# A change to a kernel

A Trainium2 kernel in raw Bass. Each change is traced through the code before it is run; then its result is given, and at the end why.

## The inputs

From the reference program:

~~~python
D_MODEL = 2048
BATCH = 1
SEQ = 256
DEPTH = 1
MIX_WIDTH = D_MODEL
DIFF_WIDTH = MIX_WIDTH // 2
MLA_WIDTH = MIX_WIDTH - DIFF_WIDTH
DH_DIFF = 64
DV_DIFF = 2 * DH_DIFF
H_DIFF = DIFF_WIDTH // DV_DIFF
QK_NOPE = 128
QK_ROPE = 64
QK_HEAD = QK_NOPE + QK_ROPE
V_MLA = 128
H_MLA = MLA_WIDTH // V_MLA
Q_LORA = 512
KV_LORA = 256
ROPE_THETA = 10000.0
D_FF = ((8 * D_MODEL + 3 * 256 - 1) // (3 * 256)) * 256
REL_BUCKETS = 32
REL_MAX_DIST = 128
Q_BLOCK = 128
EPS = 1e-6
Q_DIFF_COLS = H_DIFF * 2 * DH_DIFF
K_DIFF_COLS = H_DIFF * 2 * DH_DIFF
V_DIFF_COLS = H_DIFF * DV_DIFF
IN_COLS = Q_DIFF_COLS + K_DIFF_COLS + V_DIFF_COLS + Q_LORA + KV_LORA + QK_ROPE
N_MEM = 256
BRANCH_W = 1024
N_BRANCH = 3
CHUNK = 128
SG_GROUPS = 8
SG_GROUP_W = BRANCH_W // SG_GROUPS
SSM_GROUP_W = 16
SSM_GROUPS = BRANCH_W // SSM_GROUP_W
SSM_STATE = 64
XA_HEADS = 4
XA_HEAD_DIM = BRANCH_W // XA_HEADS
N_IN = 7 * BRANCH_W + N_BRANCH * D_MODEL
DT_MIN = 1e-3
DT_MAX = 1e-1
EIG_CLIP = 1e-4
def setup_inputs(seed=0):
    out = dict(first_inputs(seed))
    for name, value in second_inputs(seed + 1).items():
        if name != "x":
            out[name + "_2"] = value
    return out
def setup_inputs(seed=0):
    import zlib
    import numpy as np
    out = dict(_drawn_inputs(seed))
    spreads = {}
    factors = {'g_norm1': 8.0,
     'g_q_diff': 8.0,
     'g_k_diff': 8.0,
     'lambda_vecs': 8.0,
     'g_subln': 23.774,
     'g_q_a': 8.0,
     'g_kv_a': 8.0,
     'g_q_mla': 8.0,
     'g_k_mla': 8.0,
     'g_norm2': 7.068,
     'mem_norm_g_2': 41.711,
     'sg_ln_g_2': 42.456,
     'sg_ln_b_2': 64.0,
     'ssm_a_re_2': 64.0,
     'ssm_a_im_2': 26.352,
     'ssm_log_dt_2': 27.616,
     'ssm_b_re_2': 35.032,
     'ssm_b_im_2': 37.008,
     'ssm_c_re_2': 36.416,
     'ssm_c_im_2': 37.72,
     'glu_w_2': 27.0,
     'glu_b_2': 64.0,
     'pre_norm_g_2': 4.963,
     'post_norm_g_2': 8.0,
     'sg_w_2': 2.723,
     'sg_b_2': 8.0,
     'ssm_d_2': 8.0}
    for name, (base, spread) in spreads.items():
        noise = np.random.default_rng([zlib.crc32(name.encode()), seed]).standard_normal(out[name].shape)
        drawn = base * np.exp(spread * noise) if base else spread * noise
        out[name] = __import__('jax').numpy.asarray(drawn.astype(out[name].dtype))
    for name, factor in factors.items():
        out[name] = (out[name] * factor).astype(out[name].dtype)
    return out
~~~

## The kernel

This version passes the check below. Parts that the changes do not touch are left out, as marked.

~~~python
from contextlib import ExitStack, contextmanager
import numpy as np
import concourse.bass as bass
from concourse import mybir
F32 = mybir.dt.float32
F32R = mybir.dt.float32r
ALU = mybir.AluOpType
ACT = mybir.ActivationFunctionType
AXX = mybir.AxisListType.X
P = 128
SEQ = 256
TT = SEQ // P
D = 2048
KD = D // P
W = 512
# ... lines 16 to 39 left out
ROW_DMAS = len(ROWS) - len(WIDE_ROWS) + 2
SMALL_DMAS = 8
S0 = "gggg"
S1 = "gagagaga"
A4 = "aaaa"
A8 = "aaaaaaaa"
C_Q = ("gaga", "gaga", "gg")
IN_ORDER = (6, 7, 0, 1, 2, 3, 4, 5)
G8 = "gggggggg"
B2 = "bbg" * 8
B7 = "gbgbgbgbgbgbgbg"
B6 = "gbgbgbgbgbgbgg"
D_EVEN = "gbgbgbgbgbgbgbgb"
D_FIRST = "ggggggggbbbbbbbb"
D_LATE = "ggggbbgbbgbbgbbg"
RING_AGAIN = (8, 9)
BY_RING = 7
QUARTERS = 4
TAU = 64
PHASE_BLOCKS = SEQ // TAU
# ... lines 60 to 71 left out
class Place:
    SERIES = ("raw", "ring", "fold", "unit", "block", "chunk", "ada", "head", "norm", "tanh", "high", "link")
    def __init__(self, engine, name, link):
        self.engine, self.name, self.sem = engine, name, link
        self.n = dict.fromkeys(self.SERIES, 0)
        self.i, self.per = None, {}
    def at(self, series, ahead=0):
        v = self.n[series] + ahead
        return v if self.i is None or not self.per.get(series) else self.i * self.per[series] + v
# ... lines 81 to 98 left out
        before = dict(self.n)
# ... lines 100 to 108 left out
def build(nc, t, out):
    ctx = ExitStack()
    with ctx:
        def sb(name, shape, dt=F32, stack=ctx):
            return stack.enter_context(nc.sbuf_tensor(name, shape, dt))
# ... lines 114 to 118 left out
        x_hi = sb("x_hi", [P, KD, SEQ], F32R)
        x_lo = sb("x_lo", [P, KD, SEQ], F32R)
# ... lines 121 to 169 left out
        with ExitStack() as ph:
# ... lines 171 to 177 left out
            c_hi = sb("c_hi", [P, 6, SEQ], F32R, stack=ph)
# ... lines 179 to 237 left out
        psum = ctx.enter_context(nc.psum_tensor("psum", [P, 8, W], F32))
# ... lines 239 to 248 left out
        ada_summed, ada_taken = sem("ada_summed"), sem("ada_taken")
# ... lines 250 to 261 left out
        head_staged, head_turned, head_taken, head_scored = (sem("head_" + n) for n in ("staged", "turned", "taken", "scored"))
        head_max, head_exp, head_mixed, head_wT, head_wT_taken = (sem("head_" + n) for n in ("max", "exp", "mixed", "wT", "wT_taken"))
        head_out, head_scaled, head_oT, head_high, head_done = (sem("head_" + n) for n in ("out", "scaled", "oT", "high", "done"))
# ... lines 265 to 286 left out
        def _(sp):
            pl = Place(sp, "sp", None)
            views = {n: rows_view(t[n]) for n in (
                "w_ada", "w_in", "w_q_b", "w_kv_b", "w_out", "w_gate", "w_up", "w_down", "xa_wk", "xa_wv",
                "w_in_2", "glu_w", "w_branch", "w_out_2")}
            def walk(name, k, c, width=W):
                while True:
                    yield name, k, c, width
                    k += 2
            def load(seg, src=None):
                for kind in seg:
                    k, c = pl.n["fold"] % KD, pl.n["fold"] // KD * AW
                    if kind == "b":
                        s = pl.slot("ring", RING)
                        sp.wait_ge(ring_used, pl.at("ring", 1))
                        sp.dma_start(ring[:, s, :], views["w_ada"][:, k, c:c + AW]).then_inc(ring_landed[s], 16)
                        pl.step("ring")
                        pl.step("fold")
                        continue
                    s = pl.slot("raw", SLOTS)
                    sp.wait_ge(raw_used, pl.at("raw", 1))
                    if kind == "a":
                        sp.dma_start(raw[:, s, :, :].rearrange("p a n -> p (a n)"),
                                     views["w_ada"][:, k, c:c + AW]).then_inc(landed[s], 16)
                        pl.step("fold")
                    else:
                        name, k, c, width = next(src)
                        sp.dma_start(raw[:, s, :, 0:width], views[name][:, k:k + 2, bass.ds(c, width)]).then_inc(landed[s], 16)
                    pl.step("raw")
# ... lines 316 to 323 left out
            load("bbbbgggg", ahead)
            load("b" * KD)
            for m in range(3):
                load(B2, ahead)
            load(G8 + G8, ahead)
            for b in range(1, 7):
                load(B7, ahead)
            load("gbgbgg", ahead)
            load(A4)
            for b in range(3):
                load(C_Q[b], walk("w_q_b", 0, b * W, W))
            for b in range(4):
                load("g", walk("w_kv_b", 0, b * W, W))
            load(A8)
            for b in range(4):
                if b == 0:
                    load(D_FIRST[:8], walk("w_out", 0, 0, W))
                    sp.wait_ge(head_done, 2 + 16)
                    load(D_FIRST[8:])
                    continue
                load(D_LATE if b == 2 else D_EVEN, walk("w_out", 0, b * W, W))
            for b in range(4):
                load(S1 + S1, walk("w_gate", 0, b * W, W))
                load(S0 + S0, walk("w_up", 0, b * W, W))
            with pl.loop("ffn", 2, raw=16) as i:
                load(S0 + S0, walk("w_gate", 0, (i + 4) * W, W))
                load(S0 + S0, walk("w_up", 0, (i + 4) * W, W))
            with pl.loop("down", 2, raw=24) as i:
                load("g" * 12, walk("w_down", 0, i * 2 * W, W))
                load("g" * 12, walk("w_down", 0, i * 2 * W + W, W))
            with pl.loop("ffn2", 5, raw=16) as i:
                load(S0 + S0, walk("w_gate", 0, (i + 6) * W, W))
                load(S0 + S0, walk("w_up", 0, (i + 6) * W, W))
            with pl.loop("down2", 2, raw=20) as i:
                load("g" * 10, walk("w_down", 24, i * 2 * W, W))
                load("g" * 10, walk("w_down", 24, i * 2 * W + W, W))
            for part in (3, 1, 0, 2, 5, 4, 6):
                for b in range(2):
                    load(S0 + S0, walk("w_in_2", 0, part * BW + b * W, W))
            for b in range(4):
                load(S0 + S0, walk("w_in_2", 0, 7 * BW + b * W, W))
                load(S0, walk("w_branch", 0, b * W, W))
            with pl.loop("branch2", 4, raw=12) as i:
                load(S0 + S0, walk("w_in_2", 0, i * W + (7 * BW + 2 * D), W))
                load(S0, walk("w_branch", 16, i * W, W))
            for b in range(2):
                load(S0, walk("glu_w", 0, b * W, W))
            with pl.loop("branch1", 4, raw=12) as i:
                load(S0 + S0, walk("w_in_2", 0, i * W + (7 * BW + D), W))
                load(S0, walk("w_branch", 8, i * W, W))
            with pl.loop("w_out_2", 2, raw=16) as i:
                load(S0 + S0, walk("w_out_2", 0, i * 2 * W, W))
                load(S0 + S0, walk("w_out_2", 0, i * 2 * W + W, W))
# ... lines 377 to 382 left out
        def _(pe):
# ... lines 384 to 390 left out
            pe.sem_inc(ada_taken, 1)
            pe.sem_inc(head_done, 2)
            pe.sem_inc(tanh_used, 1)
            def turn(srcs, rows=P):
                bank = 4 + pl.slot("chunk", 2)
                pe.wait_ge(chunks_taken, pl.at("chunk", 1))
                for j, src in enumerate(srcs):
                    r = src.shape[0]
                    last = pe.transpose(psum[0:src.shape[1], bank, j * P:j * P + r], src, ident[0:r, 0:r])
# ... lines 400 to 411 left out
            def begin(hi, lo, tile, units, width=W):
                state.update(hi=hi, lo=lo, tile=tile, u=0, units=units, width=width)
            def multiply(seg):
                for kind in seg:
                    if kind != "g":
                        pl.step("fold")
                        pl.step("ring" if kind == "b" else "raw")
                        continue
                    pl.step("raw")
                    b, u, units, width = pl.slot("block", 2), state["u"], state["units"], state["width"]
                    if u == 0:
                        pe.wait_ge(pair_taken[b], pl.at("block", 0) // 2 + 1 if pl.i is None else taken_value(b))
                    pe.wait_ge(raw_used, pl.at("raw", SLOTS))
                    s = pl.slot("unit", SLOTS)
                    for a in range(TT):
                        for kk in range(2):
                            k = state["tile"] + 2 * u + kk
                            cut = slice(a * P, (a + 1) * P)
                            for n, (x, w) in enumerate(((state["hi"], w_hi), (state["lo"], w_hi), (state["hi"], w_lo))):
                                last = pe.matmul(pair(b)[:, a, 0:width], x[:, k, cut], w[:, s, kk, 0:width],
                                                 start=(u == 0 and kk == 0 and n == 0),
                                                 stop=(u == units - 1 and kk == 1 and n == 2))
                    last.then_inc(units_multiplied, 1)
                    pl.step("unit")
                    state["u"] += 1
                    if state["u"] == units:
                        pl.step("block")
            def taken_value(b):
                return pl.i * (pl.per["block"] // 2) + (pl.n["block"] // 2 + 1)
            def sum_ada():
                g = pl.n["ada"]
                if g < BY_RING:
                    pe.wait_ge(ring_used, RING + KD * (g + 1))
                elif g in RING_AGAIN:
                    pe.wait_ge(ring_used, RING + KD * (g + 1 - RING_AGAIN[0] + BY_RING))
                else:
                    pe.wait_ge(raw_used, pl.at("raw", SLOTS))
                pe.wait_ge(ada_taken, pl.at("ada", 1))
                at = sums_of(g)
                if g // 2 in (2, 5):
                    for j in range(2):
                        last = pe.matmul(psum[:, 6 + j, :], ones[:, :], at[:, j * W:(j + 1) * W], start=True, stop=True)
                else:
                    for j in range(8):
                        last = pe.matmul(psum[:, 6, j:j + 1], at[:, j * P:(j + 1) * P], ones[:, 0:1], start=True, stop=True)
                last.then_inc(ada_summed, 1)
                pl.step("ada")
            def turn_and_multiply(x, kinds, ready=None):
                before = pl.n["chunk"]
                operand_ready()
                pe.wait_ge(ada_taken, pl.at("ada", 1))
# ... lines 463 to 475 left out
                begin(x_hi, x_lo, 0, 8)
                for u in range(8):
                    pe.wait_ge(chunks_taken, 2 + before + u + 1)
                    multiply(kinds[u] if isinstance(kinds, list) else kinds)
# ... lines 480 to 490 left out
            multiply("b" * KD)
            pe.wait_ge(mem_scaled, 2)
            turn_all(m_tok, KD)
            sum_ada()
            operand_ready()
            for m in range(3):
                begin(x_hi, x_lo, 0, 8)
                multiply(B2)
                sum_ada()
# ... lines 500 to 507 left out
            begin(x_hi, x_lo, 0, 8)
            multiply(G8)
# ... lines 510 to 517 left out
            for n in range(1, 8):
                begin(x_hi, x_lo, 0, 8, in_width(IN_ORDER[n]))
                seg = B7 if n < 7 else B6
                multiply(seg[:8])
                if n == 4:
                    turn_latent(4, 2)
                multiply(seg[8:])
                if n == 3:
                    turn_latent(0, 4)
                if n in (3, 5, 7):
                    sum_ada()
# ... lines 529 to 542 left out
                last.then_inc(head_out, 1)
            def turn_out(s, scaled, h, bank):
                pe.wait_ge(head_scaled, h)
# ... lines 546 to 551 stand in the diff
                    for j in range(4):
                        last = pe.transpose(psum[:, 4 * s, j * P:(j + 1) * P], staged[:, s, j, :], ident[:, :])
# ... lines 554 to 563 stand in the diff
                        for a in range(TT):
                            last = pe.matmul(psum[:, 4 * s + 1 + c, a * SEQ:(a + 1) * SEQ], stT[half, s, 0, a * P:(a + 1) * P],
# ... lines 566 to 577 stand in the diff
                begin(c_hi, c_lo, 0, 2)
                multiply(C_Q[0])
            multiply(A4)
# ... lines 581 to 587 left out
            for i in range(HD // 2):
# ... lines 589 to 591 left out
                elif i == HD // 2 - 1:
# ... lines 593 to 597 left out
            pe.wait_ge(head_done, pl.at("head", 0))
            for b in range(1, 3):
                begin(c_hi, c_lo, 0, 2)
                multiply(C_Q[b])
            for b in range(4):
                begin(c_hi, c_lo, 4, 1)
                multiply("g")
            banks_free()
            def turn_mla(ahead):
                for s in range(2):
                    pe.wait_ge(head_staged, pl.at("head", ahead + s + 1))
                    for j in range(4):
                        pe.transpose(psum[:, 4 * s, j * P:(j + 1) * P], staged[:, s, j, :], ident[:, :])
                    for j in range(4):
                        last = pe.transpose(psum[0:64, 4 * s + 3, j * P:(j + 1) * P],
                                            staged[:, s, 4 + j // 2, (j % 2) * 64:(j % 2) * 64 + 64], ident[:, :])
# ... lines 614 to 634 stand in the diff
                pe.wait_ge(head_exp, pl.at("head", 2))
                multiply(A8)
                begin(x_hi, x_lo, 0, 8)
                multiply("gg")
            turn_mla(0)
            score_mla(0)
            turn_mla(2)
            score_mla(2)
            for i in range(HD // 2):
                weigh_mla(i)
                if i < HD // 2 - 2:
                    turn_mla(4)
                elif i == HD // 2 - 1:
                    first_out()
                turn_out_mla()
                if i < HD // 2 - 2:
                    score_mla(4)
                pl.step("head", 2)
            multiply("gg")
            sum_ada()
            multiply("ggg")
            pe.wait_ge(head_done, pl.at("head", 0))
            multiply(D_FIRST[7:])
            for b in range(1, 4):
                begin(x_hi, x_lo, 0, 8)
                multiply(D_LATE if b == 2 else D_EVEN)
                if b % 2:
                    sum_ada()
            def turn_hidden(n):
                pe.wait_ge(hidden_set, n)
                turn_all(hid, 4)
            def ffn_body(seg, n=None, last=False):
                begin(x_hi, x_lo, 0, 8)
                multiply(seg)
                multiply(seg)
                if n is not None:
                    turn_hidden(n)
                if last:
                    sum_ada()
                begin(x_hi, x_lo, 0, 8)
                multiply(S0 + S0)
            turn_and_multiply(xn, "ga", lambda u: pe.wait_ge(xn_set, 2 if u < 2 else 4))
            begin(x_hi, x_lo, 0, 8)
            multiply(S0 + S0)
# ... lines 679 to 682 left out
            begin(f_hi, f_lo, 0, 12)
            multiply("gg")
            turn_hidden(6)
            multiply(G8)
            operand_ready()
            multiply("gg")
            for b in range(1, 4):
                begin(f_hi, f_lo, 0, 12)
                multiply("g" * 12)
# ... lines 692 to 701 left out
            def turned_tile(name, srcs):
                to = tile(name)
                for j, src in enumerate(srcs):
                    last = pe.transpose(to[:, j * P:(j + 1) * P], src, ident[:, :])
# ... lines 706 to 708 left out
            def up_to(u):
                while pl.n["unit"] - first < u:
                    at = pl.n["unit"] - first
                    if at < 0:
                        if (at + DOWN2) % 10 == 0:
                            begin(f_hi, f_lo, 0, 10)
                    elif at >= F_END:
                        if (at - F_END) % 8 == 0:
                            begin(m_hi, m_lo, 0, 8)
                    elif at < XG_END:
                        if at % 8 == 0:
                            begin(x_hi, x_lo, 0, 8)
                    elif BR2_END <= at < GLU_END:
                        if at % 4 == 0:
                            begin(yb_hi, yb_lo, 0, 4)
                    else:
                        c = (at - (XG_END if at < BR2_END else GLU_END)) % 12
                        if c == 0:
                            begin(x_hi, x_lo, 0, 8)
                        elif c == 8:
                            begin(yo_hi, yo_lo, 0, 4)
                    multiply("g")
# ... lines 731 to 741 left out
            def read(k):
                pe.wait_ge(states_set, k + 1)
                to = tile(f"read{k}")
                for f in range(2):
                    for ri in range(2):
                        for q in range(4):
                            rows = slice(32 * q, 32 * q + 32)
                            last = pe.matmul(to[rows, f * SEQ:(f + 1) * SEQ], cT[:, ri, 2 * k + f, rows],
                                             states[:, :, ri, 4 * f + q, :], start=(ri == 0), stop=(ri == 1), skip_group_check=True)
                last.then_inc(tile_full, 1)
            def gate_z(k):
                to = tile(f"z{k}")
                for g in (2 * k, 2 * k + 1):
                    last = pe.matmul(to[:, g % 2 * 256:g % 2 * 256 + 256], sgT[:, g, :], y_x[:, :, g * P:(g + 1) * P],
# ... lines 756 to 760 left out
            def score(h):
                pe.wait_ge(q_turned, h + 1)
                to = tile(f"s{h}")
                for a in range(TT):
                    for j in range(2):
                        last = pe.matmul(to[:, a * SEQ:(a + 1) * SEQ], q_T[:, h % 2, j * SEQ + a * P:j * SEQ + (a + 1) * P],
# ... lines 767 to 771 left out
            def weigh_x(h):
                pe.wait_ge(x_wT_set, h + 1)
                to = tile(f"o{h}")
                for i in range(TT):
                    for kt in range(2):
                        last = pe.matmul(to[:, i * 256:(i + 1) * 256], x_wT[:, h % 2, kt * SEQ + i * P:kt * SEQ + (i + 1) * P],
# ... lines 778 to 927 left out
        def _(act):
# ... lines 929 to 936 left out
            def split(seg, width=W):
                for kind in seg:
                    if kind == "g":
                        s, r = pl.slot("unit", SLOTS), pl.slot("raw", SLOTS)
                        act.wait_ge(landed[r], pl.landed())
                        act.wait_ge(units_multiplied, pl.at("unit", 1))
                        act.activation(w_hi[:, s, :, 0:width], raw[:, r, :, 0:width], ACT.Copy).then_inc(hi_ready, 1)
                        pl.step("unit")
                    pl.step("raw")
            def high(hi, scales=None, shifts=None, bank=None):
# ... lines 947 to 952 left out
                if scales is None:
                    src = psum[:, bank, :]
                else:
# ... lines 956 to 959 left out
                    src = turned[:, c, :]
                act.activation(hi, src.rearrange("p (k t) -> p k t", t=SEQ), ACT.Copy).then_inc(chunks_high, 1)
# ... lines 962 to 965 left out
            def high_and_split(hi, kinds, scale=None, shift=None):
                for k in range(0, KD, 2):
                    high(hi[:, k:k + 2, :], scale and [scale(k), scale(k + 1)], shift and [shift(k), shift(k + 1)], 4 + k // 2 % 4)
                    split(kinds)
# ... lines 970 to 973 left out
            def copy_out(dst, beyond, width=W):
                p = pl.slot("block", 2)
                act.wait_ge(units_multiplied, pl.at("unit", SLOTS - beyond))
                act.activation(dst, pair(p)[:, :, 0:width], ACT.Copy).then_inc(pair_taken[p], 1)
# ... lines 978 to 1008 left out
            high_all(x_hi, KD, lambda k: col("mem_g", k))
# ... lines 1010 to 1012 left out
            split(S0)
# ... lines 1014 to 1016 left out
            split(S0)
# ... lines 1018 to 1021 left out
            split(S0)
            copy_out(k_tok[:, :, 0:W], 4)
            split(S0 + S0)
            copy_out(mem_v[:, :, 0:W], 4)
            split(S0 + S0)
            copy_out(k_tok[:, :, W:2 * W], 4)
            split(S0)
# ... lines 1029 to 1032 left out
            high_and_split(x_hi, "g", lambda k: comb[:, 0, k:k + 1], lambda k: mod_cols[:, 0, k:k + 1])
# ... lines 1034 to 1048 left out
            def high_latent(k):
                high(c_hi[:, k:k + 2, :], [col("g_q_a", k + j) if k < 4 else col("g_kv_a", k - 4 + j) for j in range(2)])
            act.wait_ge(line_out, 16)
            for n in range(1, 8):
                width = in_width(IN_ORDER[n])
                split(S0, width)
# ... lines 1055 to 1064 left out
                split(S0, width)
# ... lines 1066 to 1075 left out
            def begin_diff(ahead):
                for s in range(2):
                    act.wait_ge(head_turned, pl.at("head", ahead + s + 1))
                    act.activation(stT[:, s, 0, 0:SEQ], psum[:, 4 * s, 0:SEQ], ACT.Identity, scale=col("g_q_diff"))
                    act.activation(stT[:, s, 0, SEQ:2 * SEQ], psum[:, 4 * s, SEQ:2 * SEQ], ACT.Identity,
                                   scale=col("g_k_diff")).then_inc(head_taken, 1)
# ... lines 1082 to 1099 left out
            def high_diff(i):
                for s in range(2):
                    act.wait_ge(head_oT, pl.at("head", s + 1))
                    pl.link(act.activation(turned[:, s, 0:SEQ], psum[:, 4 * s + 3, 256:512], ACT.Identity, scale=comb[:, 2, 0:1]))
                    act.activation(x_hi[:, i * 2 + s:i * 2 + s + 1, :], turned[:, s, 0:SEQ].unsqueeze(1), ACT.Copy).then_inc(head_high, 1)
            split(A4)
# ... lines 1106 to 1116 left out
            split(C_Q[0])
            square_out()
            high_diff(HD // 2 - 1)
            pl.step("head", 2)
            pl.step("norm", 2)
            act.wait_ge(head_done, pl.at("head", 2))
            for b in range(1, 3):
                split(C_Q[b])
                copy_out(proj[:, :, (b - 1) * W:b * W], 2)
            split("g")
            copy_out(proj[:, :, 2 * W:3 * W], 1)
            evicted()
            for a in range(TT):
                act.activation(squares[:, a, 0:1536], qm[:, a, :], ACT.Square).then_inc(latent_squared, 1)
            pl.step("norm")
            for b in range(1, 4):
                split("g")
                copy_out(proj[:, :, (b + 2) * W:(b + 3) * W], 1)
            copy_out(proj[:, :, 6 * W:7 * W], 0)
            evicted()
            for a in range(TT):
                act.activation(lg[:, a, :, :].rearrange("p c (h n) -> p (c h) n", n=P),
                               kvm[:, a, :].rearrange("p (h n) -> p h n", n=256)[:, :, 0:P], ACT.Square).then_inc(latent_squared, 1)
            pl.step("norm")
            def begin_mla(ahead):
                for s in range(2):
# ... lines 1143 to 1145 left out
                    act.activation(turned[0:64, s, :], psum[0:64, 4 * s + 3, :], ACT.Copy).then_inc(head_taken, 1)
# ... lines 1147 to 1156 left out
            def high_mla(i):
                for s in range(2):
                    act.wait_ge(head_oT, pl.at("head", s + 1))
                    act.activation(x_hi[:, i * 2 + 8 + s:i * 2 + 9 + s, :], psum[:, 4 * s + 1, 256:512].unsqueeze(1),
# ... lines 1161 to 1164 left out
            for i in range(HD // 2 - 1):
                take_weights_mla()
                weights_mla(2)
                high_mla(i)
                if i < HD // 2 - 2:
                    begin_mla(4)
                pl.step("head", 2)
            split(A8 + S0)
            take_weights_mla()
            high_mla(HD // 2 - 1)
            pl.step("head", 2)
            def square_block(b, done, to):
                act.wait_ge(x1_block, done)
                for a in range(TT):
                    last = act.activation(to[a], x1[:, a, b * W:(b + 1) * W], ACT.Square, accum_out=part_sums[:, a, b:b + 1])
                pl.link(last)
                act.sem_inc(x1_squared, 1)
            spare = [x1_spare[:, a, :] for a in range(TT)]
            for b in range(4):
                seg = D_FIRST if b == 0 else D_LATE if b == 2 else D_EVEN
                split("g" * (seg[:8].count("g") - (4 if b == 0 else 0)))
                if b:
                    square_block(b - 1, b, spare)
                split("g" * seg[8:].count("g"))
            pl.step("block", 4)
            square_block(3, 4, spare)
            pl.step("norm")
            all_multiplied()
            high_and_split(x_hi, "ga", lambda k: comb[:, 1, k:k + 1], lambda k: mod_cols[:, 2, k:k + 1])
# ... lines 1194 to 1196 left out
            def ffn_body(seg, at=None):
                split(seg + seg + S0)
# ... lines 1199 to 1202 left out
                split(S0)
            split(S0)
            tanh_out(hid[:, :, :], 4)
            split(S0)
# ... lines 1207 to 1213 left out
            split(S0 + "gg")
            high_hidden(20)
            split("g" * 42)
# ... lines 1217 to 1224 left out
            def up_to(u):
                split("g" * (first + u + LEAD - pl.n["unit"]))
            def take(name, dst):
                n = TILE[name]
                act.wait_ge(tile_full, n + 1)
                act.activation(dst, psum[:, 4 + n % 2, :].rearrange("p (k t) -> p k t", t=dst.shape[2]), ACT.Copy).then_inc(
# ... lines 1231 to 1290 left out
            def high_x(k):
                high(x_hi[:, 2 * k:2 * k + 2, :], [col("pre_g", 2 * k), col("pre_g", 2 * k + 1)])
# ... lines 1293 to 1431 left out
            for b in range(4):
                split("g" * max(0, first + min(F_END + 8 * b + 8 + LEAD, OUT_END) - pl.n["unit"]))
# ... lines 1434 to 1442 left out
        def _(dve):
            pl = Place(dve, "dve", dve_link)
            link = pl.link
            def work(seg, width=W):
                for kind in seg:
                    r = pl.slot("raw", SLOTS)
                    if kind == "g":
                        s = pl.slot("unit", SLOTS)
                        dve.wait_ge(hi_ready, pl.at("unit", 1))
                        dve.tensor_tensor(w_lo[:, s, :, 0:width], raw[:, r, :, 0:width], w_hi[:, s, :, 0:width].bitcast(F32),
                                          ALU.subtract).then_inc(raw_used, 1)
                        pl.step("unit")
                    else:
                        g, k = pl.n["fold"] // KD, pl.n["fold"] % KD
                        to, c = sums_of(g), c_act[:, 2, k:k + 1]
                        if kind == "b":
                            s = pl.slot("ring", RING)
                            src = ring[:, s, :]
                            dve.wait_ge(ring_landed[s], 16 * (pl.n["ring"] // RING + 1))
                            dve.wait_ge(ring_used, pl.at("ring", RING))
                            before = g - 1 if g < BY_RING else g
                        else:
                            src = raw[:, r, :, :].rearrange("p a n -> p (a n)")
                            dve.wait_ge(landed[r], pl.landed())
                            dve.wait_ge(raw_used, pl.at("raw", SLOTS))
                            before = g
                        if k:
                            last = dve.scalar_tensor_tensor(to, src, c, to, ALU.mult, ALU.add)
                        else:
                            if before > 0:
                                dve.wait_ge(ada_summed, before)
                            last = dve.tensor_scalar(to, src, c, None, ALU.mult)
                        pl.step("fold")
                        if kind == "b":
                            last.then_inc(ring_used, 1)
                            pl.step("ring")
                            continue
                        last.then_inc(raw_used, 1)
                    pl.step("raw")
            def take_ada(g):
                dve.wait_ge(ada_summed, g + 1)
                if g // 2 in (2, 5):
                    c = g % 2 * AW
                    row = gate_row[:, c:c + AW].rearrange("p (a n) -> p a n", a=2)
                    dve.tensor_tensor(row, psum[:, 6:8, :], row, ALU.add).then_inc(ada_taken, 1)
                else:
                    m, c = {0: 0, 1: 1, 3: 2, 4: 3}[g // 2], g % 2 * 8
                    dve.tensor_tensor(mod_cols[:, m, c:c + 8], psum[:, 6, 0:8], b_cols[:, 8 * g:8 * g + 8], ALU.add).then_inc(ada_taken, 1)
            def low(hi, lo, from_turned=False, bank=None):
                c = pl.slot("chunk", 2)
                src = turned[:, c, :] if from_turned else psum[:, 4 + c, :]
                dve.wait_ge(chunks_high, pl.at("high", 1))
                dve.tensor_tensor(lo, src.rearrange("p (k t) -> p k t", t=SEQ), hi.bitcast(F32), ALU.subtract).then_inc(chunks_taken, 1)
# ... lines 1496 to 1500 left out
            def low_and_work(kinds, from_turned=False):
                for k in range(0, KD, 2):
                    low(x_hi[:, k:k + 2, :], x_lo[:, k:k + 2, :], from_turned)
# ... lines 1504 to 1528 left out
            for k in range(0, KD, 2):
                work("b")
                low(x_hi[:, k:k + 2, :], x_lo[:, k:k + 2, :], True)
            work("bbg" * 2)
            take_ada(0)
# ... lines 1534 to 1549 left out
            take_ada(1)
# ... lines 1551 to 1583 left out
            take_ada(2)
            work("bbg" * 6)
            work(S0)
            take_ada(3)
            dve.wait_ge(ada_taken, 1 + 4)
# ... lines 1589 to 1606 left out
            for n in range(1, 8):
                seg, width = B7 if n < 7 else B6, in_width(IN_ORDER[n])
                work(seg[:8], width)
                if n == 3:
                    scale_latent()
                if n == 4:
                    low_all(c_hi[:, 0:4, :], c_lo[:, 0:4, :], 4, True)
                if n in (4, 6):
                    take_ada(2 + n // 2)
# ... lines 1616 to 1618 left out
                work(seg[8:], width)
                if n == 4:
                    low_all(c_hi[:, 4:6, :], c_lo[:, 4:6, :], 2, True)
            pl.step("block", 8)
            qk_scale = head_stats[:, :].rearrange("p (a g) -> p a g", a=TT)
            def stage_diff(i, s, ahead=0):
                if i + ahead:
                    dve.wait_ge(head_turned, 2 * (i + ahead - 1) + s + 1)
                for n in range(2):
                    h = 2 * (i + ahead) + s
                    src = proj[:, :, 1024 * n + P * h:1024 * n + P * (h + 1)].rearrange("p a (c d) -> p a c d", c=2)
                    by = qk_scale[:, :, 16 * n + 2 * h:16 * n + 2 * h + 2].unsqueeze(3).to_broadcast([P, TT, 2, 64])
                    last = dve.tensor_tensor(staged[:, s, 2 * n:2 * n + 2, :].rearrange("p a (c d) -> p a c d", c=2), src, by, ALU.mult)
                last.then_inc(head_staged, 1)
            def take_out(s, h, from_turned, dst, src):
                dve.wait_ge(head_high, h)
                dve.tensor_tensor(dst, src.unsqueeze(1), from_turned, ALU.subtract).then_inc(head_done, 1)
# ... lines 1636 to 1667 left out
            def end_diff(i):
                for s in range(2):
                    h = slice(i * 2 + s, i * 2 + s + 1)
                    take_out(s, pl.at("head", s + 1), x_hi[:, h, :].bitcast(F32), x_lo[:, h, :], turned[:, s, 0:SEQ])
# ... lines 1672 to 1676 left out
            take_ada(6)
# ... lines 1678 to 1692 left out
                pl.step("head", 2)
            work(C_Q[0])
            scale_diff()
            end_diff(HD // 2 - 1)
            pl.step("head", 2)
            work(C_Q[1] + C_Q[2] + "g")
            dve.wait_ge(pe_in, 32)
            for a in range(TT):
                dve.wait_ge(latent_squared, a + 1)
                last = dve.tensor_reduce(head_stats[:, a * HD:(a + 1) * HD], squares[:, a, 0:1536].rearrange("p (h n) -> p h n", n=192), AXX, ALU.add)
            last.then_inc(norm_asked, 1)
            work("g")
            q4 = qm.rearrange("p a (h n) -> p a h n", n=192)[:, :, :, P:192]
            gain_q = pe_gain[:, 0:1, :].unsqueeze(1).to_broadcast([P, TT, HD, 64])
            dve.tensor_tensor(q4, q4, gain_q, ALU.mult)
            link(dve.tensor_tensor(k_pe[:, :, :], kpe, kpe, ALU.mult))
            work("g")
            link(dve.tensor_reduce(head_stats[:, 32:34], k_pe[:, :, :], AXX, ALU.add))
            link(dve.tensor_tensor(kpe, kpe, pe_gain[:, 1:2, :].to_broadcast([P, TT, 64]), ALU.mult))
            def rotate(dst, x, tmp, cos, sin):
                lo, hi = (slice(0, 32),), (slice(32, 64),)
                at = (slice(None),) * (len(x.shape) - 1)
                x1, x2, d1, d2 = x[at + lo], x[at + hi], dst[at + lo], dst[at + hi]
# ... lines 1716 to 1718 left out
                link(dve.tensor_tensor(d1, d1, tmp, ALU.subtract))
                link(dve.tensor_tensor(tmp, x1, sin, ALU.mult))
                link(dve.tensor_tensor(d2, d2, tmp, ALU.add))
            wide = [rope[:, n, :, :].unsqueeze(2).to_broadcast([P, TT, HD, 32]) for n in range(2)]
            rotate(q_pe[:, :, :, :], q4, rtmp[:, :, :, :], wide[0], wide[1])
            work("g")
            pl.step("block", 7)
            rotate(k_pe[:, :, :], kpe, rtmp[:, :, 0, :], rope[:, 0, :, :], rope[:, 1, :, :])
            for a in range(TT):
                dve.wait_ge(latent_squared, 3 + a)
                last = dve.tensor_reduce(head_stats[:, 16 + a * HD:16 + (a + 1) * HD], lg[:, a, :, :].rearrange("p c (h n) -> p (c h) n", n=P),
                                         AXX, ALU.add)
            link(last)
# ... lines 1732 to 1744 left out
            def stage_mla(i, ahead):
                for s in range(2):
# ... lines 1747 to 1754 left out
                                      hq.to_broadcast([P, TT, 64]), ALU.mult)
                    dve.tensor_tensor(staged[:, s, 5, :].rearrange("p (a n) -> p a n", a=TT), k_pe[:, :, :],
                                      hk.to_broadcast([P, TT, 64]), ALU.mult).then_inc(head_staged, 1)
            def max_mla(ahead):
                for s in range(2):
                    work("a")
                    finish_scores(pl.at("head", ahead + s + 1), s, SC_MLA)
            def sums_mla(ahead):
                for s in range(2):
                    dve.wait_ge(head_exp, pl.at("head", ahead + s + 1))
                    k = 8 + (pl.n["head"] + ahead) // 2 % 2 * 2
# ... lines 1766 to 1774 left out
            def end_mla(i):
                for s in range(2):
                    h = slice(i * 2 + 8 + s, i * 2 + 9 + s)
                    take_out(s, pl.at("head", s + 1), x_hi[:, h, :].bitcast(F32), x_lo[:, h, :], psum[:, 4 * s + 1, 256:512])
# ... lines 1779 to 1790 left out
            work("gg")
            scale_mla()
            work("gg")
            end_mla(HD // 2 - 1)
            pl.step("head", 2)
            take_ada(7)
            def add_gated(b, beyond, signal=True):
                p = pl.slot("block", 2)
                cut = slice(b * W, (b + 1) * W)
                dve.wait_ge(units_multiplied, pl.at("unit", SLOTS - beyond))
                gate = gate_row[:, cut].unsqueeze(1).to_broadcast([P, TT, W])
                dve.tensor_tensor(xn[:, :, cut], pair(p), gate, ALU.mult).then_inc(pair_taken[p], 1)
                pl.step("block")
                dve.wait_ge(pair_taken[p], (pl.n["block"] + 1 - p) // 2 + 1)
                link(dve.tensor_tensor(x1[:, :, cut], x1[:, :, cut], xn[:, :, cut], ALU.add))
                if signal:
                    dve.sem_inc(x1_block, 1)
            for b in range(4):
                seg = D_FIRST if b == 0 else D_LATE if b == 2 else D_EVEN
                work(seg[4 if b == 0 else 0:8])
                if b == 1:
                    dve.wait_ge(x1_in, 16)
                if b > 0:
                    add_gated(b - 1, seg[:8].count("g"))
                work(seg[8:])
                if b == 2:
                    take_ada(8)
            add_gated(3, 0)
            take_ada(9)
            dve.wait_ge(ada_taken, 1 + 10)
# ... lines 1821 to 1831 left out
            low_and_work("ga", True)
# ... lines 1833 to 1855 left out
            def ffn_body(seg, at=None, g=None):
                work(seg)
                if at is not None:
                    up_hidden(4)
                work(seg + S0)
# ... lines 1861 to 1863 left out
                if g is not None:
                    take_ada(g)
# ... lines 1866 to 1875 left out
            work("gg")
            low_hidden(20)
            work("gg" + S0)
# ... lines 1879 to 2018 left out
            def low_x(k):
                low(x_hi[:, 2 * k:2 * k + 2, :], x_lo[:, 2 * k:2 * k + 2, :], True)
# ... lines 2021 to 2310 left out
        def _(pool):
# ... lines 2312 to 2316 left out
            for name, (at, n) in ROWS.items():
                if name in WIDE_ROWS:
                    continue
                src = t[lines.get(name, name)]
                if name in ("g_q_diff", "g_k_diff"):
                    for j in range(2):
                        pool.dma_start(v_rows[at:at + 1, j * 64:j * 64 + 64], src.unsqueeze(0)).then_inc(rows_in, 16)
                else:
                    pool.dma_start(v_rows[at:at + n, :], src[0:n * P].rearrange("(k n) -> k n", n=P)).then_inc(rows_in, 16)
# ... lines 2326 to 2334 left out
            def inverse_root(slot, width, count, at=0):
                pool.wait_ge(norm_asked, pl.at("norm", 1))
                v = (head_stats if slot is None else stats[:, slot])[:, at:at + width]
                pl.link(pool.tensor_scalar(v, v, 1.0 / count, EPS, ALU.mult, ALU.add))
                pool.tensor_tensor(v, v, neg_half[:, 0:width], ALU.pow).then_inc(norm_given, 1)
# ... lines 2340 to 2461 left out
def kernel(**inputs):
# ... lines 2463 to 2467 left out
    for name, value in inputs.items():
# ... lines 2469 to 2471 left out
        elif name == "w_branch_2":
            a = a.reshape(-1, D)
        elif name != "rel_bias":
            a = a[0]
        laid[name] = a
    for name, a in laid.items():
        arrays[f"in_{name}"] = a
        ap = nc.dram_tensor(f"in_{name}", a.shape, mybir.dt.from_np(a.dtype), kind="ExternalInput").ap()
# ... lines 2480 to 2486 left out
~~~

## The check

Each version is built for the chip and then run in the instruction-level simulator with its race detector on. The run must end, and the outputs must be finite and agree with the reference within bounds. A version can fail by a data race, a semaphore race, a deadlock, NaN or inf, wrong values, a read of memory that it has not written, or a refusal by the build. The simulator fills memory that was never written with NaN and refuses most reads of bytes that still belong to an earlier tile.

## Change 1, to the kernel above

~~~diff
--- before.py
+++ after.py
@@ -546,6 +546,10 @@
                 for i in range(TT):
                     last = pe.transpose(psum[:, bank, 256 + i * P:256 + (i + 1) * P], scaled[:, i, :], ident[:, :])
                 last.then_inc(head_oT, 1)
+            def keep_busy(to):
+                width = to.shape[1]
+                for _ in range(6):
+                    pe.matmul(to, c_hi[:, 0, 0:P], c_hi[:, 0:2, :].rearrange("p k t -> p (k t)")[:, 0:width], start=True, stop=True)
             def turn_diff(ahead):
                 for s in range(2):
                     pe.wait_ge(head_staged, pl.at("head", ahead + s + 1))
@@ -554,10 +558,12 @@
                     last.then_inc(head_turned, 1)
             def score_diff(ahead):
                 for s in range(2):
-                    pe.wait_ge(head_taken, pl.at("head", ahead + s + 1))
                     if ahead:
                         pe.wait_ge(head_max, pl.at("head", ahead + s - 1))
-                    elif s == 1:
+                        if s == 0:
+                            keep_busy(psum[:, 1, :])
+                    pe.wait_ge(head_taken, pl.at("head", ahead + s + 1))
+                    if not ahead and s == 1:
                         pe.wait_ge(ada_taken, pl.at("ada", 1))
                     for c in range(2):
                         half = slice(64 * c, 64 * c + 64)
@@ -566,12 +572,14 @@
                                              stT[half, s, 0, SEQ:2 * SEQ], start=True, stop=True)
                     last.then_inc(head_scored, 1)
             def weigh_diff(i):
+                keep_busy(psum[:, 0, :])
                 for s in range(2):
                     turn_weights(s, lg[:, s, 0, :], head_mixed, pl.at("head", s + 1))
                 for s in range(2):
                     weigh(s, stT[:, s, 1, :], lambda kt: proj[:, kt, i * 256 + 2048 + s * P:i * 256 + 2048 + (s + 1) * P],
                           pl.at("head", s + 1), 4 * s + 3)
             def turn_out_diff():
+                keep_busy(psum[:, 3, 256:512])
                 for s in range(2):
                     turn_out(s, staged[:, s, 4:6, :], pl.at("head", s + 1), 4 * s + 3)
             def first_latent():
@@ -614,21 +622,25 @@
                     last.then_inc(head_turned, 1)
             def score_mla(ahead):
                 for s in range(2):
-                    pe.wait_ge(head_taken, pl.at("head", ahead + s + 1))
                     if ahead:
                         pe.wait_ge(head_exp, pl.at("head", ahead + s - 1))
+                        if s == 0:
+                            keep_busy(psum[:, 2, :])
+                    pe.wait_ge(head_taken, pl.at("head", ahead + s + 1))
                     for a in range(TT):
                         to = psum[:, 4 * s + 2, a * SEQ:(a + 1) * SEQ]
                         pe.matmul(to, stT[:, s, 0, a * P:(a + 1) * P], stT[:, s, 0, SEQ:2 * SEQ], start=True, stop=False)
                         last = pe.matmul(to, turned[0:64, s, a * P:(a + 1) * P], turned[0:64, s, SEQ:2 * SEQ], start=False, stop=True)
                     last.then_inc(head_scored, 1)
             def weigh_mla(i):
+                keep_busy(psum[:, 0, :])
                 for s in range(2):
                     turn_weights(s, lg[:, s, 0, :], head_exp, pl.at("head", s + 1))
                 for s in range(2):
                     weigh(s, stT[:, s, 1, :], lambda kt: kvm[:, kt, i * 512 + s * 256 + P:i * 512 + (s + 1) * 256],
                           pl.at("head", s + 1), 4 * s + 1)
             def turn_out_mla():
+                keep_busy(psum[:, 1, 256:512])
                 for s in range(2):
                     turn_out(s, scaled_mla[:, s, :, :], pl.at("head", s + 1), 4 * s + 1)
             def first_out():
~~~

### Trace

1. The hunks, in order.
   - Hunk 1 adds `keep_busy(to)`: six PE matmuls, stationary `c_hi[:, 0, 0:P]`, moving `c_hi[:, 0:2, :]` cut to the width of `to`, `start=True, stop=True`, no semaphore.
   - Hunk 2, `score_diff`: the `head_max` wait moves ahead of `head_taken`; a burst into all of bank 1 sits between them for s=0 when `ahead` is nonzero. The `ada_taken` wait stays for `ahead`=0, s=1.
   - Hunk 3, `weigh_diff`: a burst into bank 0 before `turn_weights`. `turn_out_diff`: a burst into bank 3, columns 256:512, before `turn_out`.
   - Hunk 4, `score_mla`: the same reordering with `head_exp`, burst into bank 2. `weigh_mla`: bank 0. `turn_out_mla`: bank 1, columns 256:512.

2. Are the operands legal? `c_hi` is `[P, 6, SEQ]` in F32R, the dtype and tensor that `multiply` already feeds to the PE. `c_hi[:, 0:2, :]` flattens to 512 contiguous columns, so width 512 or 256 fits. Stationary is 128x128, output 128 partitions by 512 or 256 fp32, at most 2 KiB, one bank. The new name `keep_busy` is a local function defined before its calls. Legal.

3. Is `c_hi[:, 0:2]` written before the first burst? ACT's `high_latent` writes it and increments `chunks_high`; DVE's `low` waits on that and increments `chunks_taken`. The latent is turned as `turn_latent(0, 4)` then `turn_latent(4, 2)`, three chunks of two tiles. In `turn`, `pe.wait_ge(chunks_taken, pl.at("chunk", 1))` on a two-slot ring, with the count starting at 2 (`chunks_taken, 2 + before + u + 1` shows that offset), means chunk n waits until chunk n-2 is taken. The third latent chunk therefore waits on the first, which is `c_hi[:, 0:2]`. No NaN comes from here.

4. Is `c_hi` still alive in the MLA phase? It is allocated on `ph`, and the old last reader is `begin(c_hi, c_lo, 4, 1)` before `turn_mla(0)`. Which later buffers reuse those bytes, and when they are first written, is in lines left out. The burst results are garbage by design, but a later buffer's write to those bytes before a burst, or unordered with one, would matter; this stays undecided.

5. `score_diff`, s=0, `ahead`=2: the wait is `head_max` at 2+0-1 = 1, so DVE has taken the maximum of the earlier s=0 head whose scores stand in bank 1 (`4 * s + 1 + c`, c=0). Could ACT's exponential still read bank 1, with only the postponed `head_taken` ordering it? ACT's exponential in the diff phase is left out, so neither reading follows from the print. For MLA, the wait is `head_exp`, which comes after the exponential of the head in bank 2 (`4 * s + 2`); that burst is ordered against both readers of bank 2 that the names show.

6. Bank 0 in `weigh_mla(0)`: last written by `turn_mla(2)` for s=0 and read by ACT in `begin_mla`. `score_mla(2)` waited for `head_taken` at 2+0+1 = 3 and then 4 before PE reached `weigh_mla`. ACT's read of bank 0 is over. Where a trip has `turn_mla(4)`, it is followed by `score_mla(4)` and its `head_taken` waits in the same way. `score_diff` keeps the same waits for bank 0. The weight transposes are in hidden lines, so their bank is not named here.

7. Bank 3 in `turn_out_diff`. Who uses it? `weigh(s, ..., 4 * s + 3)` with s=0 accumulates the head output into bank 3 and ends in `last.then_inc(head_out, 1)`. Then `turn_out` does `pe.wait_ge(head_scaled, h)` and transposes `scaled`, here `staged[:, s, 4:6, :]`, to `psum[:, bank, 256 + i * P:...]`, columns 256 to 511 of the same bank. The output proper is two row blocks of 128 columns, below 256. Something must read that lower half of bank 3 between `head_out` and `head_scaled`. PE, GpSimd and DMA cannot read PSUM, so it is VectorE or ScalarE.

8. What orders that read against the new burst? Take i = HD//2 - 2 = 2 (HD = 8). The printed MLA loop has neither `turn_mla` nor `first_out` at this index, and the diff loop's branches have the same shape, with some lines left out. MLA, which is fully printed, gives the safe case:
   - PE runs `weigh_mla(2)`: turns weights for s=0 and 1, then weighs s=0 into bank 1 and s=1 into bank 5.
   - `head_out` for s=0 fires on completion; the scaler starts reading bank 1, lower half, to fill `scaled_mla[:, 0]`.
   - PE goes directly to `turn_out_mla()`, whose first line is now `keep_busy(psum[:, 1, 256:512])`: six writes into bank 1, no wait.
   - Only after them comes `pe.wait_ge(head_scaled, pl.at("head", 1))`, that is 2*2+1 = 5.
   The weigh of s=1 depends on its own turned weights, not on the scaling of s=0. The wait that separated the bank's reader from PE's next write now stands behind six writes.

9. Are disjoint columns enough? The burst spares columns 0:256, so no value is overwritten; `start=True` clears only written-bits over the bank, and the weigh group is complete, while the transposes start afresh. Values therefore stay right if nothing else happens. But the Trainium skill's PSUM page says a TensorE write and a VectorE or ScalarE read in one bank and 32-partition quadrant collide even at disjoint columns, with no arbitration, and that guarding must go by bank and quadrant. Both accesses cover all 128 partitions, so all four quadrants of bank 1 meet.

10. Do other trips close it? For i=0 and 1, `turn_mla(4)` sits between and waits on `head_staged` for later heads; whether DVE stages those after scaling is partly hidden. At i=3, `first_out` waits on `head_exp`, which says nothing of scaling, and then runs multiplies gated on weights. Trip i=2 has no intervening wait, so those do not matter.

11. Do the bursts hang anything? They have no increments, and the swapped waits are the same pair in another order, with `head_max` and `head_exp` referring to the previous pair, already in progress on engines that do not depend on this score. No cycle shows.

12. Weighing: the fault of steps 7 to 10 follows from printed lines and is open on every run, since nothing orders the scaling read before the burst. Step 5 is a possible second case of the same class, and step 4 a possible unseen one. Values would probably survive, so the first complaint expected is an unordered same-bank access pair in PSUM, in the diff phase's bank 3 or the MLA phase's bank 1.

Verdict before the run: it fails with a data race (chance of passing: 24 in 100).

### Result

The version failed with a data race.

~~~text
PsumBankConflict: PSUM bank conflict (core 0): Activation READ(psum) and the earlier PE WRITE(psum) both use PSUM bank 3, partitions 0-31, and nothing orders them: the earlier instruction is PE instruction #1367 and engine Activation is only synchronized with PE instructions through #1353.
Prior Instruction I-3695 :  PE Matmult out=[dt.float32@psum_set+1792:[[4096, 128], [1, 256]]] in=[dt.float32r@c_hi_set:[[1536, 128], [1, 256]], dt.float32r@c_hi_set:[[1536, 128], [1, 128]]] start_tensor_calc=True stop_tensor_calc=True tile_size=(128, 128) tile_position=(0, 0) 
Current Instruction I-12545 : ACT Activation wait:S[head_out]>=1 out=[dt.float32@staged_set+512:[[1536, 128], [1, 128]], dt.float32@stats_set+10:[[24, 128], [1, 1]]] in=[dt.float32@psum_set+1536:[[4096, 128], [1, 128]], 0, 0.08838834764831845, 0] func=ActivationFunctionType.Square 
~~~

## Trying a fix

Steps 7 to 9 found it. The earlier PE write at psum+1792 is the burst in `turn_out_diff`, bank 3, column 256; the ACT Square waiting for `head_out` >= 1 reads columns 0:128 there. `turn_out_mla` repeats it in bank 1. Both bursts need `head_scaled` for s=0 first.

~~~diff
--- before.py
+++ after.py
@@ -580,4 +580,5 @@
                           pl.at("head", s + 1), 4 * s + 3)
             def turn_out_diff():
+                pe.wait_ge(head_scaled, pl.at("head", 1))
                 keep_busy(psum[:, 3, 256:512])
                 for s in range(2):
@@ -641,4 +642,5 @@
                           pl.at("head", s + 1), 4 * s + 1)
             def turn_out_mla():
+                pe.wait_ge(head_scaled, pl.at("head", 1))
                 keep_busy(psum[:, 1, 256:512])
                 for s in range(2):
~~~

Each burst now stands behind the wait that already ordered the s=0 transposes into its bank, and still precedes the s=1 wait. The transposes then overwrite its columns. The value equals the one `turn_out` waits for next, so no new deadlock arises. What remains is a fault hidden so far: `c_hi` bytes reused by left-out lines during the MLA phase, or a reader of bank 1 in `score_diff`. Chance of passing: 72 in 100.

The patched version passed the check.

The run confirms that both bursts are accepted once `head_scaled` for s=0 stands ahead of them; the patched version was not run on a chip. It cures the fault. The bursts no longer fill the wait for the s=0 scaling, only the time before the s=1 wait. The forecast's two hidden faults were guesses at left-out lines, and the run showed neither.

## Why change 1 failed

The deciding rule is in the message and in the Trainium skill's PSUM page: two engines may not touch one bank and quadrant unordered, disjoint columns included. That page says the chip raises `PSUM_COLLISION` and that colliding reads mostly return wrong data, so a chip is harmed where the accesses overlap in time. Before the change, `pe.wait_ge(head_scaled, h)` in `turn_out` came ahead of PE's next write to the bank.

The trace in hindsight. The forecast of the trace was right, by the right cause. Steps 7 to 9 decided it: bank 3, `head_out`, the late `head_scaled` wait, disjoint columns not enough.

Step 12 is false for a chip in "Values would probably survive": colliding reads mostly return wrong data by the PSUM page. Step 8 is false in "MLA, which is fully printed": the body of `weigh` and `take_weights_mla` are left out. So step 12's "follows from printed lines" is too strong as well. Its i=2 case was not the one reported; the message shows `head_out`>=1, the diff phase's first head, on trip i=0, so step 10's "those do not matter" is false of the diff phase. The counts that steps 6 and 8 give for MLA are false too: the head series carries on from the diff phase's eight heads (`2 + 16` on `head_done`), so 3 and 4 are 11 and 12, and 5 is 13.

Steps 3 to 7 rested in part on left-out lines. The patched version keeps the bursts into banks 0, 1 and 2 of steps 5 and 6, and their reads of `c_hi` in MLA, and the check accepts them. It also keeps step 12's second burst, into the MLA phase's bank 1, now behind its wait; whether that burst races without the wait was not run alone.

To carry over. When filler matmuls are put before a wait, name the PSUM bank they write and check, by bank and quadrant rather than by column, that every ScalarE or VectorE read or write there is ordered before or after them.
